# A change to a kernel

A Trainium2 kernel in raw Bass. Each change is traced through the code before it is run; then its result is given, and at the end why.

## The inputs

From the reference program:

~~~python
D_MODEL = 1024
BATCH = 1
SEQ = 256
DEPTH = 2
GRID_W = 64
CTX_LEN = 256
HEAD_DIM = D_MODEL // 16
N_ATT_HEADS = 6
N_ATT_KV = 2
N_NA_HEADS = 4
N_RET_HEADS = 6
ATT_Q = N_ATT_HEADS * HEAD_DIM
ATT_KV = N_ATT_KV * HEAD_DIM
NA_W = N_NA_HEADS * HEAD_DIM
RET_W = N_RET_HEADS * HEAD_DIM
MIX_W = ATT_Q + NA_W + RET_W
IN_COLS = ATT_Q + 2 * ATT_KV + 3 * NA_W + 4 * RET_W
Q_BLOCK = 128
NA_WIN_ROWS = 8
NA_WIN_COLS = 16
RET_CHUNK = 128
ROPE_THETA = 10000.0
N_EXPERTS = 16
N_EXPERT_GROUPS = 4
TOP_GROUPS = 1
TOP_K = 2
D_EXPERT = 512
EPS = 1e-6
NEG_INF = -1e30
kernel_name = 'hybrid_diffusion_trunk'
_drawn_inputs = setup_inputs
def setup_inputs(seed: int = 0) -> dict:
    key = jax.random.key(seed)
    ks = jax.random.split(key, 21)
    nrm = jax.random.normal
    f = jnp.float32
    sd = D_MODEL ** -0.5
    decay_init = jnp.log(2.0 ** (5.0 + jnp.arange(N_RET_HEADS, dtype=f)) - 1.0)
    return {
        'x': nrm(ks[0], (BATCH, SEQ, D_MODEL), f),
        'c': nrm(ks[1], (BATCH, D_MODEL), f),
        'ctx': nrm(ks[2], (BATCH, CTX_LEN, D_MODEL), f),
        'c_ctx': nrm(ks[3], (D_MODEL,), f),
        'w_ada': nrm(ks[4], (DEPTH, D_MODEL, 6 * D_MODEL), f) * (0.5 * sd),
        'b_ada': 0.02 * nrm(ks[5], (DEPTH, 6 * D_MODEL), f),
        'norm1_g': 1.0 + 0.02 * nrm(ks[6], (DEPTH, D_MODEL), f),
        'norm2_g': 1.0 + 0.02 * nrm(ks[7], (DEPTH, D_MODEL), f),
        'w_in': nrm(ks[8], (DEPTH, D_MODEL, IN_COLS), f) * sd,
        'q_norm_g': 1.0 + 0.02 * nrm(ks[9], (DEPTH, HEAD_DIM), f),
        'k_norm_g': 1.0 + 0.02 * nrm(ks[10], (DEPTH, HEAD_DIM), f),
        'na_rpb': 0.1 * nrm(ks[11], (DEPTH, N_NA_HEADS, 2 * NA_WIN_ROWS - 1, 2 * NA_WIN_COLS - 1), f),
        'ret_decay': decay_init[None, None, :] + 0.05 * nrm(ks[12], (DEPTH, 2, N_RET_HEADS), f),
        'mix_g': 1.0 + 0.02 * nrm(ks[13], (DEPTH, MIX_W), f),
        'w_out': nrm(ks[14], (DEPTH, MIX_W, D_MODEL), f) * MIX_W ** -0.5,
        'w_router': nrm(ks[15], (D_MODEL, N_EXPERTS), f) * sd,
        'b_router': 0.01 * nrm(ks[16], (N_EXPERTS,), f),
        'w_exp1': nrm(ks[17], (DEPTH, N_EXPERTS, D_MODEL, D_EXPERT), f) * sd,
        'w_exp3': nrm(ks[18], (DEPTH, N_EXPERTS, D_MODEL, D_EXPERT), f) * sd,
        'w_exp2': nrm(ks[19], (DEPTH, N_EXPERTS, D_EXPERT, D_MODEL), f) * D_EXPERT ** -0.5,
        'final_g': 1.0 + 0.02 * nrm(ks[20], (D_MODEL,), f),
    }
def setup_inputs(seed=0):
    import zlib
    import numpy as np
    out = dict(_drawn_inputs(seed))
    spreads = {}
    factors = {'q_norm_g': 8.0, 'k_norm_g': 8.0, 'na_rpb': 2.988, 'mix_g': 2.745, 'final_g': 2.939}
    for name, (base, spread) in spreads.items():
        noise = np.random.default_rng([zlib.crc32(name.encode()), seed]).standard_normal(out[name].shape)
        drawn = base * np.exp(spread * noise) if base else spread * noise
        out[name] = __import__('jax').numpy.asarray(drawn.astype(out[name].dtype))
    for name, factor in factors.items():
        out[name] = (out[name] * factor).astype(out[name].dtype)
    return out
~~~

## The kernel

This version passes the check below. Parts that the changes do not touch are left out, as marked.

~~~python
from contextlib import ExitStack
import numpy as np
import concourse.bass as bass
from concourse import mybir
F32 = mybir.dt.float32
F32R = mybir.dt.float32r
I32 = mybir.dt.int32
U32 = mybir.dt.uint32
ALU = mybir.AluOpType
ACT = mybir.ActivationFunctionType
X_AXIS = mybir.AxisListType.X
P = 128
D = 1024
DEPTH = 2
KD = D // P
SEQ = 256
CTX = 256
NT = (SEQ + CTX) // P
LT = SEQ // P
HD = 64
GRID_W = 64
IN_COLS = 2944
# ... lines 23 to 27 left out
HALF = 512
# ... lines 29 to 31 left out
N_Q, N_K, N_V = 640, 896, 1152
R_Q, R_K, R_V, R_G = 1408, 1792, 2176, 2560
# ... lines 34 to 39 stand in the diff
ADA_RET = range(6, 12)
ADA_MERGE = [range(12, 14), range(21, 22)]
ADA_ROUTE = [range(14, 16), range(22, 23)]
ADA_SLOTS = [range(16, 20), range(23, 24)]
ADA_COMBINE = range(20, 21)
_ada_first = [0] * (DEPTH * N_ADA)
WIN0, WOUT0, MOE0 = [0] * DEPTH, [0] * DEPTH, [0] * DEPTH
STREAM = [("ada", ADA_START), ("ada", ADA_NORM), ("win", 0), ("ada", ADA_RET), ("ada", ADA_MERGE[0]), ("wout", 0),
          ("ada", ADA_ROUTE[0]), ("ada", ADA_SLOTS[0]), ("moe", 0), ("ada", ADA_COMBINE), ("win", 1),
          ("ada", ADA_MERGE[1]), ("wout", 1), ("ada", ADA_ROUTE[1]), ("ada", ADA_SLOTS[1]), ("moe", 1)]
_b = 0
for _kind, _what in STREAM:
    if _kind == "ada":
        for _job in _what:
            _ada_first[_job] = _b
# ... lines 55 to 66 stand in the diff
    width = win_cols(n)
    if t < q_tiles(l):
        return [(0, width)]
    out = []
    for a, b in ((A_K, N_Q), (N_K, R_Q), (R_K, R_G)):
        a, b = max(a - n * HALF, 0), min(b - n * HALF, width)
# ... lines 73 to 81 stand in the diff
    for _what, _count in (("norm1", NT), ("merge", q_tiles(_l)), ("norm2", q_tiles(_l))):
        ROWS_BEFORE[_l, _what] = _n
        _n += _count
PAIRS = {
    "A": [(A_Q + 128 * i, True) for i in range(3)] + [(A_K, False)],
# ... lines 87 to 104 left out
UNITS = [units(l) for l in range(DEPTH)]
UNITS_BEFORE = [0, len(UNITS[0])]
# ... lines 107 to 113 left out
SCORE_BANK = [0, 1, 6]
# ... lines 115 to 155 left out
def trunk(nc, g, out):
    mod_d = nc.dram_tensor("mod_scratch", [DEPTH, 2, 6 * D], F32).ap()
    rpb_d = nc.dram_tensor("rpb_scratch", [DEPTH * 4 * 15, 128], F32).ap()
    near_d = nc.dram_tensor("bias_scratch", [DEPTH * 4 * 15, GRID_W, GRID_W], F32).ap()
    h2_d = [nc.dram_tensor(f"h2_scratch{l}", [q_tiles(l) * P, D], F32).ap() for l in range(DEPTH)]
    slot_d = [nc.dram_tensor(f"slot_token_scratch{l}", [P * SLOT_T[l], 1], U32).ap() for l in range(DEPTH)]
    y_d = [nc.dram_tensor(f"y_scratch{l}", [P * SLOT_T[l], D], F32).ap() for l in range(DEPTH)]
    with ExitStack() as ctx:
        def sb(name, shape, dt=F32):
            return ctx.enter_context(nc.sbuf_tensor("sb_" + name, shape, dt))
        def sem(name):
            return ctx.enter_context(nc.semaphore(name))
# ... lines 168 to 183 stand in the diff
        c_col = sb("c_col", [P, KD, 2])
        w_rt = sb("w_router", [P, KD, N_EXP])
        b_rt = sb("b_router", [P, N_EXP])
        qk_gain = sb("qk_gain", [P, DEPTH, 2, HD])
        lg = sb("log_decay", [P, 4, 2 * DEPTH * N_RH])
        lgt = sb("log_decay_tmp", [P, 2, 2 * DEPTH * N_RH])
        cols = sb("norm_cols", [P, 5, KD])
# ... lines 191 to 201 left out
        rowbuf = R2
# ... lines 203 to 210 left out
        ps = ctx.enter_context(nc.psum_tensor("ps", [P, 8, HALF], F32))
        w_full = [sem(f"w_full{i}") for i in range(RING)]
        w_used = sem("w_used")
        in_c, in_x, in_tables, in_const, in_decay = sem("in_c"), sem("in_x"), sem("in_tables"), sem("in_const"), sem("in_decay")
        in_rpb, rpb_out, bias_spread = sem("in_rpb"), sem("rpb_out"), sem("bias_spread")
        in_brow = [sem(f"in_brow{i}") for i in range(2)]
        mod_out = [sem(f"mod_out{i}") for i in range(2)]
        in_brow_first, mod_out_first = sem("in_brow_first"), sem("mod_out_first")
        in_cols, cols_ready = sem("in_cols"), sem("cols_ready")
        in_rows, in_mix, in_gate, in_bias = sem("in_rows"), sem("in_mix"), sem("in_gate"), sem("in_bias")
# ... lines 221 to 225 left out
        ov_w_in = [sem(f"ov_w_in{l}") for l in range(DEPTH)]
        ov_xg_in = [sem(f"ov_xg_in{l}") for l in range(DEPTH)]
        ov_y_out = [sem(f"ov_y_out{l}") for l in range(DEPTH)]
        fin_in, res_out = sem("fin_in"), sem("res_out")
        dve_step, act_step = sem("dve_step"), sem("act_step")
        pad_zero, eps_set = sem("pad_zero"), sem("eps_set")
        silu_c, decay_u, decay_ready = sem("silu_c"), sem("decay_u"), sem("decay_ready")
# ... lines 233 to 238 stand in the diff
        pair_mm, pair_act, pair_dve = sem("pair_mm"), sem("pair_act"), sem("pair_dve")
        score_mm, max_ready, probs_ready = sem("score_mm"), sem("max_ready"), sem("probs_ready")
# ... lines 241 to 251 left out
        ov_pe = [sem(f"ov_pe{l}") for l in range(DEPTH)]
        ov_act = [sem(f"ov_act{l}") for l in range(DEPTH)]
# ... lines 254 to 260 stand in the diff
            return R3[0:2, 1, (job % 2) * HALF:(job % 2 + 1) * HALF]
        def row_uses(job):
            return (job - N_FIRST) // 2 + 1
# ... lines 264 to 267 left out
        xg = [Z[:, 1024 * i:1024 * (i + 1)] for i in range(2)]
        xgT = [Z[:, 2048 + 1024 * i:3072 + 1024 * i].rearrange("p (k t) -> p k t", k=KD) for i in range(2)]
        s1 = Z[:, 4096:4608]
        act_sb = Z[:, 4608:5120]
# ... lines 272 to 277 stand in the diff
            eng.wait_ge(slots_ready, l + 1)
            n_ov = eng.value_load(ovinfo[0:1, 0:1], min_val=0, max_val=OV_MAX[0])
# ... lines 280 to 289 left out
        def _(sp):
            def load(b, dst, src):
                if b >= RING:
                    sp.wait_ge(w_used, b - RING + 1)
                sp.dma_start(dst, src).then_inc(full(b)[0], 16)
# ... lines 295 to 305 left out
            sp.dma_start(c_raw[:, 0, :], g["c"].rearrange("o (p k) -> p (o k)", k=KD)).then_inc(in_c, 16)
            sp.dma_start(c_raw[:, 1, :], g["c_ctx"].rearrange("(p k) -> p k", k=KD)).then_inc(in_c, 16)
            ada(ADA_START)
            ada(ADA_NORM)
            for l in range(DEPTH):
                for n in range(N_WIN):
                    if l == 0 and n == 0:
# ... lines 313 to 319 stand in the diff
                    ada(ADA_RET)
                ada(ADA_MERGE[l])
                for n in range(N_WOUT):
                    b = WOUT0[l] + n
                    load(b, slot(b).rearrange("p (k c) -> p k c", k=KD),
                         g["w_out"][l].rearrange("(p k) c -> p k c", k=KD)[:, :, n * HALF:(n + 1) * HALF])
# ... lines 326 to 329 left out
                def turn(e, b0, off):
                    for m, src in enumerate((w13(g["w_exp1"], l, e), w2(l, e - 1), w13(g["w_exp3"], l, e))):
                        b = b0 + m
                        sp.wait_ge(w_used, off + b - RING + 1)
                        sp.dma_start(slot(b), src).then_inc(full(b)[0], 16)
# ... lines 335 to 342 left out
                def ov_tile(t, n_ov):
                    eid = sp.value_load(ovinfo[0:1, 1 + t:2 + t], min_val=0, max_val=N_EXP - 1)
                    for m, src in enumerate((w13(g["w_exp1"], l, eid), w13(g["w_exp3"], l, eid), w2(l, eid))):
                        sp.dma_start(ring[:, m, :], src).then_inc(ov_w_in[l], 16)
                    sp.wait_ge(ov_pe[l], 4 * t + 4)
                    sp.nop()
                overflow(sp, l, ov_tile, lambda: sp.wait_ge(w_used, MOE0[l] + N_MOE))
# ... lines 350 to 352 left out
        def _(pe):
            mm, tp = nc.tensor.matmul, nc.tensor.transpose
            def ada(jobs, bank0=0):
                for job in jobs:
# ... lines 357 to 359 left out
                    pe.wait_ge(*full(b))
# ... lines 361 to 363 left out
                    last.then_inc(w_used, 1)
            def rows_transposed(n):
                pe.wait_ge(row_ready, n + 1)
                if n >= 2:
                    pe.wait_ge(rowT_act, n - 1)
                    pe.wait_ge(rowT_dve, n - 1)
                src = rowbuf[:, n % 2, :].rearrange("p (c k) -> p k c", k=KD)
                for half in range(2):
                    for q in range(4):
                        last = tp(ps[:, 2 + 2 * (n % 2) + half, q * P:(q + 1) * P], src[:, 4 * half + q, :], ident)
                    last.then_inc(rowT_mm, 1)
            def projection(l):
                first = ROWS_BEFORE[l, "norm1"]
# ... lines 377 to 402 stand in the diff
                    if job >= 4:
# ... lines 404 to 411 left out
            def attention(l):
                us, before = UNITS[l], UNITS_BEFORE[l]
                def scores(i):
# ... lines 415 to 417 left out
                    bank = ps[:, SCORE_BANK[n % 3], :]
# ... lines 419 to 531 left out
            def moe(l):
# ... lines 533 to 560 left out
                def y(e, i):
# ... lines 562 to 566 left out
                    for k in range(KF):
                        for half in range(2):
# ... lines 569 to 571 left out
                            w_hi, w_lo = w2_hi[:, k % 2, cols], w2_lo[:, k % 2, cols]
# ... lines 573 to 632 left out
            for l in range(DEPTH):
# ... lines 634 to 662 left out
                pe.sem_inc(w_used, N_WOUT)
# ... lines 664 to 676 left out
        NORMS_BEFORE = {(0, "norm1"): 0, (0, "norm2"): NT, (1, "norm1"): NT + q_tiles(0),
                        (1, "norm2"): 2 * NT + q_tiles(0), "final": 2 * NT + q_tiles(0) + q_tiles(1)}
# ... lines 679 to 682 left out
        def _(act):
            A = nc.scalar.activation
            step = [0]
            def square_sqrt(x, dst, k):
                A(dst, x, ACT.Square, accum_out=ss[:, k:k + 1]).then_inc(row_sq, 1)
                act.wait_ge(row_sq, k + 1)
                A(rstd[:, k:k + 1], ss[:, k:k + 1], ACT.Sqrt, bias=eps[:], scale=1.0 / D).then_inc(row_std, 1)
            def norm_stat(l, what, t):
                n, k = ROWS_BEFORE[l, what] + t, NORMS_BEFORE[l, what] + t
                if what == "norm2":
                    act.wait_ge(x_upd, 2 * (NT * l + t + 1))
                elif l:
# ... lines 695 to 700 stand in the diff
            def rows_moved(n, t):
                act.wait_ge(rowT_mm, 2 * n + 1)
                A(T[:, 0:4, t * P:(t + 1) * P], ps[:, 2 + 2 * (n % 2), :].rearrange("p (k c) -> p k c", k=4),
                  ACT.Copy).then_inc(rowT_act, 1)
            def cols_moved(l, t):
# ... lines 706 to 715 stand in the diff
                    rows_moved(n + t, t)
                    if t + 2 < count:
                        norm_stat(l, what, t + 2)
            def attention(l):
                us, before = UNITS[l], UNITS_BEFORE[l]
# ... lines 721 to 729 left out
                def transposed_moved(i):
# ... lines 731 to 734 left out
                    A(R2[:, 1, (n % 2) * HALF:(n % 2) * HALF + cols], ps[:, 2 + n % 2, 0:cols],
                      ACT.Copy).then_inc(pT_ev, 1)
# ... lines 737 to 741 left out
            def retention(l):
                lag, ahead = const("lag"), const("ahead")
                def decays(r):
# ... lines 745 to 749 left out
                    A(near, ahead, ACT.Exp, scale=lg[:, 0, f:f + 1]).then_inc(decay_exp, 1)
                    A(far, lag, ACT.Exp, bias=lg[:, 2, f:f + 1], scale=lg[:, 0, f:f + 1]).then_inc(decay_exp, 1)
                    if r:
                        act.wait_ge(w_ready, head)
                    A(T[:, 6, 0:LAGS], behind, ACT.Exp, scale=lg[:, 1, b:b + 1]).then_inc(decay_exp, 1)
                    A(T[:, 7, 0:LAGS], lag, ACT.Exp, bias=lg[:, 2, b:b + 1], scale=lg[:, 1, b:b + 1]).then_inc(decay_exp, 1)
                def moved(r):
                    head, nq = l * N_RH + r, q_tiles(l)
                    act.wait_ge(ro_mm, head + 1)
                    A(z[:, 0:nq, R_Q + HD * r:R_Q + HD * (r + 1)],
                      ps[:, 7 - 2 * (head % 2), 0:nq * HD].rearrange("p (t d) -> p t d", d=HD),
                      ACT.Copy).then_inc(ro_ev, 1)
# ... lines 762 to 772 left out
            def moe(l):
# ... lines 774 to 827 left out
            def ov_tile(l):
                def tile(t, _):
                    act.wait_ge(ov_pe[l], 4 * t + 1)
                    A(xgT[0], ps[:, 4:6, :].rearrange("p b (k c) -> p (b k) c", k=4), ACT.Copy).then_inc(ov_act[l], 1)
                    act.wait_ge(ov_pe[l], 4 * t + 2)
                    A(s1, ps[:, 0, :], ACT.Silu).then_inc(ov_act[l], 1)
                    act.wait_ge(ov_pe[l], 4 * t + 3)
                    A(ov_actT, ps[:, 6, :].rearrange("p (k c) -> p k c", k=KF), ACT.Copy).then_inc(ov_act[l], 1)
                    act.wait_ge(ov_pe[l], 4 * t + 4)
                    A(ybuf[0].rearrange("p (b c) -> p b c", b=2), ps[:, 2:4, :], ACT.Copy).then_inc(ov_act[l], 1)
                return tile
            def combine(l, tiles):
                for t in tiles:
                    act.wait_ge(yg_in[t], 32 * (l + 1))
                    A(yg[t][:, 0, :], yg[t][:, 0, :], ACT.Copy, scale=rw[:, t, 0:1]).then_inc(comb_mul, 1)
# ... lines 843 to 848 left out
            A(c_col[:].rearrange("p k s -> p s k"), c_raw[:], ACT.Silu).then_inc(silu_c, 1)
            act.wait_ge(decay_u, 1)
            A(lgt[:, 0, :], lgt[:, 0, :], ACT.Exp, scale=-1.0).then_inc(decay_u, 1)
            act.wait_ge(in_x, 16 * NT)
            act.wait_ge(eps_set, 1)
            for l in range(DEPTH):
# ... lines 855 to 857 left out
                norm_stat(l, "norm1", 0)
                norm_stat(l, "norm1", 1)
# ... lines 860 to 862 left out
                norm_stat(l, "norm1", 2)
                cols_moved(l, 1)
                if l:
                    combine(0, (3,))
                norm_stat(l, "norm1", 3)
                cols_moved(l, 2)
# ... lines 869 to 884 stand in the diff
                        job = l * N_PAIRS + PAIR_FIRST[group] + i
                        if job % 2 == 0:
                            cols = P * (nq if is_q else NT)
                            act.wait_ge(pair_mm, job + 1)
                            A(T[:, PAIR_SLOT[group] + i, 0:cols], ps[:, 2 + job % 4, 0:cols], ACT.Copy,
# ... lines 890 to 904 left out
                for t in range(nq):
# ... lines 906 to 908 left out
                    A(hr[:, t, :], hss[:, t, :], ACT.Sqrt, bias=eps[:], scale=1.0 / HD).then_inc(mg_std, 1)
# ... lines 910 to 915 left out
                A(rtmp[:, 0:nq * N_EXP], rtmp[:, 0:nq * N_EXP], ACT.Exp).then_inc(rt_exp, 1)
# ... lines 917 to 924 left out
        def _(dve):
            V = nc.vector
            step = [0]
            def link(ins):
                step[0] += 1
                ins.then_inc(dve_step, 1)
                dve.wait_ge(dve_step, step[0])
            def tt(o, a, b, op):
                return V.tensor_tensor(o, a, b, op)
# ... lines 934 to 940 left out
            def norm_row(l, what, t):
# ... lines 942 to 946 left out
                tt(rowbuf[:, n % 2, :], rowbuf[:, n % 2, :], rows[2 * s + 1], ALU.add).then_inc(row_ready, 1)
# ... lines 948 to 954 left out
            def scaled_row(l, t):
                n, k = ROWS_BEFORE[l, "norm1"] + t, NORMS_BEFORE[l, "norm1"] + t
                dve.wait_ge(row_std, k + 1)
                link(V.reciprocal(rstd[:, k:k + 1], rstd[:, k:k + 1]))
                V.tensor_scalar(rowbuf[:, n % 2, :], X[:, t, :], rstd[:, k:k + 1], None, ALU.mult).then_inc(row_ready, 1)
# ... lines 960 to 969 stand in the diff
                              ps[:, 3 + 2 * (n % 2), :].rearrange("p (k c) -> p k c", k=4)).then_inc(rowT_dve, 1)
            def ada_moved(jobs, bank0=0):
                for job in jobs:
                    if job < N_FIRST:
                        dve.wait_ge(in_brow_first, 16)
                    else:
                        dve.wait_ge(in_brow[job % 2], 16 * row_uses(job))
                    dve.wait_ge(w_used, ADA_BLOCK[job] + 1)
# ... lines 978 to 1006 left out
                dve.wait_ge(qk_ready, NT * l + t + 1)
# ... lines 1008 to 1016 stand in the diff
                            qk_squares(l, tile)
                    if i == first[3]:
                        dve.wait_ge(qk_std, l + 1)
                        link(V.reciprocal(hr[:, :, 0:8], hr[:, :, 0:8]))
                        for tile in range(LT):
                            qk_norm(l, tile)
                    if i == first[4]:
                        for tile in range(LT, NT):
                            qk_norm(l, tile)
# ... lines 1026 to 1032 stand in the diff
                v = R3[:].rearrange("p a b -> p (a b)").rearrange("p (n k) -> p n k", k=GRID_W)
                tt(v, v, const("mask").unsqueeze(1).to_broadcast([P, 32, GRID_W]), ALU.add).then_inc(bias_ready, 1)
            def pairs_moved(l, group):
                for i, (_, is_q) in enumerate(PAIRS[group]):
# ... lines 1037 to 1045 left out
            def attention(l):
                us, before = UNITS[l], UNITS_BEFORE[l]
# ... lines 1048 to 1065 left out
            def retention(l):
# ... lines 1067 to 1078 left out
                def weighted(r):
                    for j, (_, _, table) in enumerate(jobs):
                        job = RJ_BEFORE[l] + r * nj + j
                        dve.wait_ge(rscore_mm, job + 1)
                        before = r * nj + j - 4
                        if before >= 0:
                            dve.wait_ge(ro_mm, l * N_RH + before // nj + 1)
# ... lines 1086 to 1102 left out
            def merge_row(l, t):
                n = ROWS_BEFORE[l, "merge"] + t
                row = rowbuf[:, n % 2, :]
# ... lines 1106 to 1121 left out
            def routing(l):
# ... lines 1123 to 1166 left out
                chosen, _ = first_of_max(hi1, 4, const("down")[:, 0:4])
# ... lines 1168 to 1221 left out
            def moe(l):
# ... lines 1223 to 1227 left out
                def gated(e, i):
                    n = l * N_EXP + e
                    dve.wait_ge(w_used, i * RING + (moe_block(l, e, 1) + 1))
# ... lines 1231 to 1234 left out
                def y_moved(e, i):
                    n = l * N_EXP + e
                    dve.wait_ge(w_used, i * RING + (moe_block(l, e, 2) + 1))
                    if n >= 2:
                        dve.wait_ge(y_out[e % 2], i * 16 + 16 * (n // 2))
                    V.tensor_copy(ybuf[e % 2][:, HALF:], ps[:, 3, :]).then_inc(y_dve, 1)
                def w2_rests(e, i):
                    n, b = l * N_EXP + e, moe_block(l, e, 2)
                    for u in range(2 * KF):
                        at = slice(u % 2 * HALF, (u % 2 + 1) * HALF)
                        dve.wait_ge(w2_rounded, i * 4 * KF + (2 * KF * n + u + 1))
                        tt(w2_lo[:, u % 4 // 2, at], ring[:, b % RING, u * HALF:(u + 1) * HALF],
                           w2_hi[:, u % 4 // 2, at].bitcast(F32), ALU.subtract).then_inc(w2_split, 1)
                def actT_rest(e, i):
                    n = l * N_EXP + e
                    dve.wait_ge(aT_hi, i * 2 + (n + 1))
                    tt(actT_lo[:, e % 2, :, :].rearrange("p k c -> p (k c)"), ps[:, 6, :],
                       actT_hi[:, e % 2, :, :].rearrange("p k c -> p (k c)").bitcast(F32), ALU.subtract).then_inc(aT_ev, 1)
# ... lines 1253 to 1276 left out
            def combine(l, tiles):
                done = sum(q_tiles(m) for m in range(l))
                dve.wait_ge(in_gate, 32 * (2 * l + 2))
                for t in tiles:
# ... lines 1281 to 1289 stand in the diff
            dve.wait_ge(in_decay, 16)
            x, t0, t1, acc = lg[:, 3, :], lgt[:, 0, :], lgt[:, 1, :], lg[:, 0, :]
# ... lines 1292 to 1307 left out
            for l in range(DEPTH):
# ... lines 1309 to 1316 left out
                    dve.wait_ge(in_const, 16 * N_CONST_LOADS)
                    link(V.tensor_scalar(qk_gain[:, :, 0, :], qk_gain[:, :, 0, :], HD ** -0.5, None, ALU.mult))
# ... lines 1319 to 1324 stand in the diff
                    scaled_row(l, 1)
                for t in range(NT):
                    cols_moved(l, t)
                    if t + 2 < NT:
                        if l:
# ... lines 1330 to 1335 stand in the diff
                pairs_moved(l, "N")
                attention(l)
# ... lines 1338 to 1355 left out
                dve.wait_ge(in_gate, 32 * (2 * l + 1))
                for job in ADA_MERGE[l]:
                    dve.wait_ge(mod_out[job % 2], 16 * row_uses(job))
# ... lines 1359 to 1388 left out
        def _(pool):
            dma = pool.dma_start
            def bcast(ap, n=P):
                return ap.partition_broadcast(n)
            def brow(job):
                src = g["b_ada"][job // N_ADA, (job % N_ADA) * HALF:(job % N_ADA + 1) * HALF]
                dma(modrow(job), bcast(src, 2)).then_inc(in_brow[job % 2], 16)
            def modulation_out(jobs):
                for job in jobs:
                    pool.wait_ge(ada_ev, job + 1)
                    l, n = job // N_ADA, job % N_ADA
                    dma(mod_d[l, :, n * HALF:(n + 1) * HALF], modrow(job)).then_inc(mod_out[job % 2], 16)
                    pool.wait_ge(mod_out[job % 2], 16 * row_uses(job))
                    if any(first <= job and job + 2 < end for first, end in ADA_RUNS):
                        brow(job + 2)
            def norm_cols(l):
                def column(v):
                    return v.rearrange("(p k) -> p k", k=KD)
                for s in range(2):
                    dma(cols[:, 2 * s, :], column(mod_d[l, s, D:2 * D])).then_inc(in_cols, 16)
                    dma(cols[:, 2 * s + 1, :], column(mod_d[l, s, 0:D])).then_inc(in_cols, 16)
                dma(cols[:, 4, :], column(g["norm1_g"][l])).then_inc(in_cols, 16)
            def norm_rows(l, streams):
                for s in range(streams):
                    dma(rows[2 * s], bcast(mod_d[l, s, 4 * D:5 * D])).then_inc(in_rows, 16)
                    dma(rows[2 * s + 1], bcast(mod_d[l, s, 3 * D:4 * D])).then_inc(in_rows, 16)
# ... lines 1415 to 1421 stand in the diff
                    for r in range(2):
                        for h in range(4):
                            row = (l * 4 + h) * 15 + 7 - (2 * t + r)
                            dma(v[r * GRID_W:(r + 1) * GRID_W, h, t],
                                near_d[row:row + 4].rearrange("k q c -> q k c")).then_inc(in_bias, 16)
            dma(Z[0:2, 0:N_FIRST * HALF], bcast(g["b_ada"][0, 0:N_FIRST * HALF], 2)).then_inc(in_brow_first, 16)
            dma(ids[:], g["ids"]).then_inc(in_const, 16)
            dma(w_rt[:], g["w_router"].rearrange("(p k) e -> p k e", k=KD)).then_inc(in_const, 16)
            dma(b_rt[:], bcast(g["b_router"])).then_inc(in_const, 16)
# ... lines 1431 to 1436 stand in the diff
                dma(mod_d[0, :, a:b], Z[0:2, a:b]).then_inc(mod_out_first, 16)
                pool.wait_ge(mod_out_first, 16 if jobs == ADA_START else 32)
# ... lines 1439 to 1448 stand in the diff
            pool.wait_ge(rpb_out, 16)
            for l in range(DEPTH):
                src = bass.AP(rpb_d.tensor, l * 60 * P + 63, [[P, 60], [-1, GRID_W], [1, GRID_W]])
                dma(near_d[l * 60:(l + 1) * 60], src).then_inc(bias_spread, 16)
# ... lines 1453 to 1458 stand in the diff
                pool.wait_ge(score_mm, UNITS_BEFORE[l] + len(UNITS[l]))
                for job in ADA_MERGE[1] if l else ADA_RET[0:2]:
                    brow(job)
                dma(R3[:, 0, :], bcast(g["mix_g"][l])).then_inc(in_mix, 16)
# ... lines 1463 to 1468 left out
                norm_rows(l, nq // LT)
                for t in range(nq):
                    n = ROWS_BEFORE[l, "norm2"] + t
                    pool.wait_ge(row_ready, n + 1)
# ... lines 1473 to 1480 stand in the diff
                modulation_out(ADA_ROUTE[l])
                pool.wait_ge(slots_ready, l + 1)
# ... lines 1483 to 1489 left out
                dma(slot_tok[:, 0:SLOT_T[l]], slot_d[l].rearrange("(p n) o -> p (n o)", n=SLOT_T[l])).then_inc(slot_in, 16)
# ... lines 1491 to 1496 left out
                def y_store(e):
# ... lines 1498 to 1500 left out
                    dma(y_rows[:, e, :], ybuf[e % 2]).then_inc(y_out[e % 2], 16)
                gather(0, xg[0], xg_in[0])
                gather(1, xg[1], xg_in[1])
# ... lines 1504 to 1511 stand in the diff
                        gather(e, xg[e % 2], xg_in[e % 2])
# ... lines 1513 to 1518 left out
                pool.wait_ge(y_zero, 16 * sum(OV_MAX[:l + 1]))
                def ov_tile(t, _):
                    gather(N_EXP + t, xg[0], ov_xg_in[l])
                    pool.wait_ge(ov_act[l], 4 * t + 4)
                    dma(y_rows[:, N_EXP + t, :], ybuf[0]).then_inc(ov_y_out[l], 16)
# ... lines 1524 to 1533 left out
                else:
                    dma(R3[:, 0, :], bcast(g["final_g"])).then_inc(fin_in, 16)
            for t in range(LT):
                pool.wait_ge(fin_ready, t + 1)
                dma(out[0, t * P:(t + 1) * P], rowbuf[:, t, :]).then_inc(res_out, 16)
            pool.wait_ge(res_out, 16 * LT)
# ... lines 1540 to 1555 left out
~~~

## The check

Each version is built for the chip and then run in the instruction-level simulator with its race detector on. The run must end, and the outputs must be finite and agree with the reference within bounds. A version can fail by a data race, a semaphore race, a deadlock, NaN or inf, wrong values, a read of memory that it has not written, or a refusal by the build. The simulator fills memory that was never written with NaN and refuses most reads of bytes that still belong to an earlier tile.

## Change 1, to the kernel above

~~~diff
--- before.py
+++ after.py
@@ -34,6 +34,7 @@
 OV_MAX = [7, 3]
 SLOT_T = [N_EXP + n for n in OV_MAX]
 RING = 6
+WIN_UNITS = 4
 N_ADA, N_WIN, N_WOUT, N_MOE = 12, 6, 2, 3 * N_EXP
 ADA_START = range(0, 4)
 ADA_NORM = range(4, 6)
@@ -55,12 +56,16 @@
             _b += 1
     else:
         {"win": WIN0, "wout": WOUT0, "moe": MOE0}[_kind][_what] = _b
-        _b += {"win": N_WIN, "wout": N_WOUT, "moe": N_MOE}[_kind]
+        _b += {"win": N_WIN + 1, "wout": N_WOUT, "moe": N_MOE}[_kind]
+HOLES = [w + N_WIN - 1 for w in WIN0]
+assert all(h % RING == RING - 1 for h in HOLES)
 ADA_BLOCK = tuple(_ada_first)
 N_FIRST = 6
 ADA_RUNS = ((6, 14), (14, 21), (21, 22), (22, 24))
 def q_tiles(l):
     return NT if l < DEPTH - 1 else LT
+def win_block(l, n):
+    return WIN0[l] + n + (n == N_WIN - 1)
 def win_cols(n):
     return min(HALF, IN_COLS - n * HALF)
 def needed(l, t, n):
@@ -73,9 +78,11 @@
         if a < b:
             out.append((a, b))
     return out
-PROJ = [[(n, t) for n in range(N_WIN) for t in range(NT) if needed(l, t, n)] for l in range(DEPTH)]
+PASSES = [(0, (0, 1)), (0, (2, 3))] + [(n, (0, 1, 2, 3)) for n in range(1, N_WIN)]
+PROJ = [[(n, t) for n, tiles in PASSES for t in tiles if needed(l, t, n)] for l in range(DEPTH)]
 PROJ_BEFORE = [0, len(PROJ[0])]
-PROJ_BANKS = [6, 7, 0, 1]
+def proj_bank(n, t):
+    return (6, 7, 0, 1)[t] if n % 2 == 0 else 2 + t
 ROWS_BEFORE = {}
 _n = 0
 for _l in range(DEPTH):
@@ -168,16 +175,24 @@
         X = sb("x", [P, NT, D])
         with nc.sbuf_tensor("sb_transposed", [P, 8, NT * P], F32) as T:
             pass
+        with nc.sbuf_tensor("sb_h_hi", [P, KD, NT * P], F32R) as h_hi:
+            pass
         w2_hi = sb("w2_hi", [P, 2, D], F32R)
         w2_lo = sb("w2_lo", [P, 2, D], F32R)
         Z = sb("z", [P, NT * IN_COLS])
-        ring = sb("ring", [P, RING, 4096])
+        with nc.sbuf_tensor("sb_ring", [P, RING, 4096], F32) as ring:
+            pass
+        sb("ring_head", [P, RING - 1, 4096])
+        win_hi = sb("win_hi", [P, WIN_UNITS, HALF], F32R)
+        win_lo = sb("win_lo", [P, WIN_UNITS, HALF], F32R)
+        with nc.sbuf_tensor("sb_h_lo", [P, KD, NT * P], F32R) as h_lo:
+            pass
         R1 = sb("r1", [P, 2, 1024])
+        R3 = sb("r3", [P, 2, 1024])
         with nc.sbuf_tensor("sb_r2", [P, 2, 1024], F32) as R2:
             pass
         actT_hi = sb("actT_hi", [P, 2, KF, P], F32R)
         actT_lo = sb("actT_lo", [P, 2, KF, P], F32R)
-        R3 = sb("r3", [P, 2, 1024])
         C = sb("constants", [P, N_CONST])
         ids = sb("ids", [P, SLOT_T[0] + NT], U32)
         c_raw = sb("c_raw", [P, 2, KD])
@@ -233,6 +248,8 @@
         ada_mm, ada_ev = sem("ada_mm"), sem("ada_ev")
         row_sq, row_std, row_ready = sem("row_sq"), sem("row_std"), sem("row_ready")
         rowT_mm, rowT_act, rowT_dve = sem("rowT_mm"), sem("rowT_act"), sem("rowT_dve")
+        h_round, h_split = sem("h_round"), sem("h_split")
+        win_rounded, win_split, win_free = sem("win_rounded"), sem("win_split"), sem("win_free")
         proj_mm, proj_act, proj_dve = sem("proj_mm"), sem("proj_act"), sem("proj_dve")
         qk_ss, qk_std, qk_ready = sem("qk_ss"), sem("qk_std"), sem("qk_ready")
         bias_ready, na_done = sem("bias_ready"), sem("na_done")
@@ -254,7 +271,9 @@
         ov_dve = [sem(f"ov_dve{l}") for l in range(DEPTH)]
         comb_mul, moe_x, fin_ready = sem("comb_mul"), sem("moe_x"), sem("fin_ready")
         def full(b):
-            return w_full[b % RING], 16 * (b // RING + 1)
+            skipped = sum(h < b and h % RING == b % RING for h in HOLES)
+            return w_full[b % RING], 16 * (b // RING + 1 - skipped)
+        rpb_pad = Z[0:120, 4096:4096 + P]
         def modrow(job):
             if job < N_FIRST:
                 return Z[0:2, job * HALF:(job + 1) * HALF]
@@ -272,6 +291,7 @@
         ov_actT = Z[:, 5120:5632].rearrange("p (k t) -> p k t", k=KF)
         ybuf = [Z[:, 6144 + 1024 * i:7168 + 1024 * i] for i in range(2)]
         yg = [Z[:, 2048 * i:2048 * (i + 1)].rearrange("p (k c) -> p k c", k=2) for i in range(NT)]
+        moe_gate = [Z[:, NT * IN_COLS - D * (2 - s):NT * IN_COLS - D * (1 - s)] for s in range(2)]
         rtmp = Z[:, 8192:8192 + 30 * 64 + 64]
         rows = [Z[:, 1024 * i:1024 * (i + 1)] for i in range(5)]
         def overflow(eng, l, tile, ready):
@@ -313,7 +333,7 @@
                         sp.wait_ge(in_cols, 16 * 5)
                     if l and n == 1:
                         sp.wait_ge(yg_in[NT - 1], 32)
-                    b, c = WIN0[l] + n, win_cols(n)
+                    b, c = win_block(l, n), win_cols(n)
                     load(b, slot(b)[:, 0:KD * c].rearrange("p (k c) -> p k c", k=KD),
                          g["w_in"][l].rearrange("(p k) c -> p k c", k=KD)[:, :, n * HALF:n * HALF + c])
                 if l == 0:
@@ -377,26 +397,36 @@
                 rows_transposed(first)
                 rows_transposed(first + 1)
                 pe.wait_ge(ada_ev, (ADA_COMBINE if l else ADA_NORM)[-1] + 1)
-                for i, (n, t) in enumerate(PROJ[l]):
-                    job, b = PROJ_BEFORE[l] + i, WIN0[l] + n
-                    if i < NT:
-                        pe.wait_ge(rowT_act, first + t + 1)
-                        pe.wait_ge(rowT_dve, first + t + 1)
-                    if job >= 4:
-                        pe.wait_ge(proj_act if job % 2 == 0 else proj_dve, (job - 4) // 2 + 1)
-                    pe.wait_ge(*full(b))
-                    w = ring[:, b % RING, 0:KD * win_cols(n)].rearrange("p (k c) -> p k c", k=KD)
-                    bank = ps[:, PROJ_BANKS[job % 4], :]
-                    for lo, hi in needed(l, t, n):
-                        for k in range(KD):
-                            last = mm(bank[:, lo:hi], T[:, k, t * P:(t + 1) * P], w[:, k, lo:hi],
-                                      start=(k == 0), stop=(k == KD - 1))
-                    last.then_inc(proj_mm, 1)
-                    if i in (1, 2):
-                        rows_transposed(first + i + 1)
-                    if i + 1 == len(PROJ[l]) or PROJ[l][i + 1][0] != n:
-                        pe.wait_ge(proj_mm, job + 1)
-                        pe.sem_inc(w_used, 1)
+                job = PROJ_BEFORE[l]
+                for i, (n, tiles) in enumerate(PASSES):
+                    tiles = [t for t in tiles if needed(l, t, n)]
+                    pe.wait_ge(h_split, NT * l + tiles[-1] + 1)
+                    if n >= 2:
+                        before = PROJ_BEFORE[l] + sum(m < n - 1 for m, _ in PROJ[l])
+                        pe.wait_ge(proj_act, (before + 1) // 2)
+                        pe.wait_ge(proj_dve, before // 2)
+                    for k in range(KD):
+                        u = (len(PASSES) * l + i) * KD + k
+                        pe.wait_ge(win_split, u + 1)
+                        w_hi, w_lo = win_hi[:, u % WIN_UNITS, :], win_lo[:, u % WIN_UNITS, :]
+                        for t in tiles:
+                            x_hi, x_lo = h_hi[:, k, t * P:(t + 1) * P], h_lo[:, k, t * P:(t + 1) * P]
+                            for lo, hi in needed(l, t, n):
+                                o = ps[:, proj_bank(n, t), lo:hi]
+                                mm(o, x_hi, w_hi[:, lo:hi], start=(k == 0), stop=False)
+                                mm(o, x_hi, w_lo[:, lo:hi], start=False, stop=False)
+                                last = mm(o, x_lo, w_hi[:, lo:hi], start=False, stop=(k == KD - 1))
+                            if k == KD - 1:
+                                last.then_inc(proj_mm, 1)
+                                job += 1
+                        if k < KD - 1:
+                            last.then_inc(win_free, 1)
+                    if i == 0:
+                        rows_transposed(first + 2)
+                        rows_transposed(first + 3)
+                    else:
+                        pe.wait_ge(proj_mm, job)
+                        pe.sem_inc(w_used, 2 if n == N_WIN - 1 else 1)
             def pairs(l, group):
                 for i, (c0, is_q) in enumerate(PAIRS[group]):
                     job = l * N_PAIRS + PAIR_FIRST[group] + i
@@ -695,6 +725,8 @@
                     act.wait_ge(moe_x, sum(q_tiles(m) for m in range(l - 1)) + t + 1)
                 if n >= 2:
                     act.wait_ge(rowT_mm, 2 * (n - 1))
+                if what == "norm1" and t >= 2:
+                    act.wait_ge(h_split, NT * l + t - 1)
                 if h2_stored(n, n % 2):
                     act.wait_ge(h2_out[n % 2], h2_stored(n, n % 2))
                 square_sqrt(X[:, t, :], rowbuf[:, n % 2, :], k)
@@ -706,10 +738,29 @@
                 n, s = ROWS_BEFORE[l, "norm1"] + t, 2 * (t // LT)
                 act.wait_ge(cols_ready, l + 1)
                 act.wait_ge(rowT_mm, 2 * n + 1)
+                row = rowbuf[:, n % 2, :].rearrange("p (k c) -> p k c", k=KD)
                 for k in range(4):
-                    last = A(T[:, k, t * P:(t + 1) * P], ps[:, 2 + 2 * (n % 2), k * P:(k + 1) * P], ACT.Identity,
+                    last = A(row[:, k, :], ps[:, 2 + 2 * (n % 2), k * P:(k + 1) * P], ACT.Identity,
                              bias=cols[:, s + 1, k:k + 1], scale=cols[:, s, k:k + 1])
                 last.then_inc(rowT_act, 1)
+                act.wait_ge(rowT_act, n + 1)
+                act.wait_ge(rowT_dve, n + 1)
+                A(h_hi[:, :, t * P:(t + 1) * P], row, ACT.Copy).then_inc(h_round, 1)
+            def win_rounds(l, i):
+                n = PASSES[i][0]
+                b, c = win_block(l, n), win_cols(n)
+                act.wait_ge(*full(b))
+                for k in range(KD):
+                    u = (len(PASSES) * l + i) * KD + k
+                    p, kk = (u - WIN_UNITS) // KD, (u - WIN_UNITS) % KD
+                    if p >= len(PASSES) * l:
+                        if kk < KD - 1:
+                            act.wait_ge(win_free, p * (KD - 1) + kk + 1)
+                        else:
+                            done = sum(len([t for t in tiles if needed(l, t, m)])
+                                       for m, tiles in PASSES[:p - len(PASSES) * l + 1])
+                            act.wait_ge(proj_mm, PROJ_BEFORE[l] + done)
+                    A(win_hi[:, u % WIN_UNITS, 0:c], ring[:, b % RING, k * c:(k + 1) * c], ACT.Copy).then_inc(win_rounded, 1)
             def norm(l, what, count):
                 n = ROWS_BEFORE[l, what]
                 for t in range(count):
@@ -869,16 +920,23 @@
                 cols_moved(l, 3)
                 if l == 0:
                     act.wait_ge(mod_out_first, 32)
+                    act.wait_ge(rpb_out, 16)
+                act.wait_ge(w_used, win_block(l, 0))
+                win_rounds(l, 0)
+                win_rounds(l, 1)
+                win_rounds(l, 2)
                 std_after = next(i for i, (n, _) in enumerate(PROJ[l]) if n == 2)
                 for i, (n, t) in enumerate(PROJ[l]):
                     job = PROJ_BEFORE[l] + i
+                    if 2 <= n and PROJ[l][i - 1][0] != n:
+                        win_rounds(l, n + 1)
                     if i == std_after:
                         act.wait_ge(qk_ss, NT * (l + 1))
                         A(hr[:, :, 0:8], hss[:, :, 0:8], ACT.Sqrt, bias=eps[:], scale=1.0 / HD).then_inc(qk_std, 1)
                     if job % 2 == 0:
                         act.wait_ge(proj_mm, job + 1)
                         for lo, hi in needed(l, t, n):
-                            last = A(z[:, t, n * HALF + lo:n * HALF + hi], ps[:, PROJ_BANKS[job % 4], lo:hi], ACT.Copy)
+                            last = A(z[:, t, n * HALF + lo:n * HALF + hi], ps[:, proj_bank(n, t), lo:hi], ACT.Copy)
                         last.then_inc(proj_act, 1)
                 def pairs_moved(group):
                     for i, (_, is_q) in enumerate(PAIRS[group]):
@@ -960,10 +1018,22 @@
             def cols_moved(l, t):
                 n, s = ROWS_BEFORE[l, "norm1"] + t, 2 * (t // LT)
                 dve.wait_ge(rowT_mm, 2 * n + 2)
+                row = rowbuf[:, n % 2, :].rearrange("p (k c) -> p k c", k=KD)
                 for k in range(4):
-                    last = V.tensor_scalar(T[:, 4 + k, t * P:(t + 1) * P], ps[:, 3 + 2 * (n % 2), k * P:(k + 1) * P],
+                    last = V.tensor_scalar(row[:, 4 + k, :], ps[:, 3 + 2 * (n % 2), k * P:(k + 1) * P],
                                            cols[:, s, 4 + k:5 + k], cols[:, s + 1, 4 + k:5 + k], ALU.mult, ALU.add)
                 last.then_inc(rowT_dve, 1)
+                dve.wait_ge(h_round, NT * l + t + 1)
+                tt(h_lo[:, :, t * P:(t + 1) * P], row, h_hi[:, :, t * P:(t + 1) * P].bitcast(F32),
+                   ALU.subtract).then_inc(h_split, 1)
+            def win_rests(l, i):
+                n = PASSES[i][0]
+                b, c = win_block(l, n), win_cols(n)
+                for k in range(KD):
+                    u = (len(PASSES) * l + i) * KD + k
+                    dve.wait_ge(win_rounded, u + 1)
+                    tt(win_lo[:, u % WIN_UNITS, 0:c], ring[:, b % RING, k * c:(k + 1) * c],
+                       win_hi[:, u % WIN_UNITS, 0:c].bitcast(F32), ALU.subtract).then_inc(win_split, 1)
             def rows_moved(n, t):
                 dve.wait_ge(rowT_mm, 2 * n + 2)
                 V.tensor_copy(T[:, 4:8, t * P:(t + 1) * P],
@@ -1008,9 +1078,14 @@
             def projection(l):
                 if l == 0:
                     dve.wait_ge(mod_out_first, 32)
+                    dve.wait_ge(rpb_out, 16)
+                for i in range(3):
+                    win_rests(l, i)
                 first = {n: next(i for i, (m, _) in enumerate(PROJ[l]) if m == n) for n in range(N_WIN)}
                 for i, (n, t) in enumerate(PROJ[l]):
                     job = PROJ_BEFORE[l] + i
+                    if 2 <= n and i == first[n]:
+                        win_rests(l, n + 1)
                     if i == first[2]:
                         dve.wait_ge(proj_act, (PROJ_BEFORE[l] + first[1] + 1) // 2)
                         for tile in range(NT):
@@ -1026,7 +1101,7 @@
                     if job % 2 == 1:
                         dve.wait_ge(proj_mm, job + 1)
                         for lo, hi in needed(l, t, n):
-                            last = V.tensor_copy(z[:, t, n * HALF + lo:n * HALF + hi], ps[:, PROJ_BANKS[job % 4], lo:hi])
+                            last = V.tensor_copy(z[:, t, n * HALF + lo:n * HALF + hi], ps[:, proj_bank(n, t), lo:hi])
                         last.then_inc(proj_dve, 1)
             def bias(l):
                 dve.wait_ge(in_bias, 16 * 16 * (l + 1))
@@ -1281,9 +1356,9 @@
                     dve.wait_ge(comb_mul, done + t + 1)
                     y0, y1 = yg[t][:, 0, :], yg[t][:, 1, :]
                     link(V.scalar_tensor_tensor(out=y0, in0=y1, scalar=rw[:, t, 1:2], in1=y0, op0=ALU.mult, op1=ALU.add))
-                    link(tt(y0, y0, R1[:, t // LT, :], ALU.mult))
+                    link(tt(y0, y0, moe_gate[t // LT], ALU.mult))
                     tt(X[:, t, :], X[:, t, :], y0, ALU.add).then_inc(moe_x, 1)
-            V.memset(R3[0:120, 0, 0:P], 0.0).then_inc(pad_zero, 1)
+            V.memset(rpb_pad, 0.0).then_inc(pad_zero, 1)
             V.memset(hss[:], 1.0).then_inc(pad_zero, 1)
             V.memset(eps[:], EPS).then_inc(eps_set, 1)
             nl = 2 * DEPTH * N_RH
@@ -1319,6 +1394,7 @@
                 else:
                     combine(0, (0,))
                     ada_moved(ADA_COMBINE)
+                    dve.wait_ge(mod_out[ADA_COMBINE[-1] % 2], 16 * row_uses(ADA_COMBINE[-1]))
                     norm_cols(1)
                     combine(0, (1,))
                     scaled_row(l, 0)
@@ -1330,6 +1406,7 @@
                             combine(0, (t + 2,))
                         scaled_row(l, t + 2)
                 projection(l)
+                dve.wait_ge(proj_mm, PROJ_BEFORE[l] + len(PROJ[l]))
                 bias(l)
                 V.tensor_scalar(behind, const("lag"), 0.0, None, ALU.min).then_inc(behind_ready, 1)
                 pairs_moved(l, "A")
@@ -1415,7 +1492,7 @@
                 dma(rows[4], bcast(g["norm2_g"][l])).then_inc(in_rows, 16)
             def gates(l, k):
                 for s in range(2):
-                    dma(R1[:, s, :], bcast(mod_d[l, s, (3 * k + 2) * D:(3 * k + 3) * D])).then_inc(in_gate, 16)
+                    dma(moe_gate[s] if k else R1[:, s, :], bcast(mod_d[l, s, (3 * k + 2) * D:(3 * k + 3) * D])).then_inc(in_gate, 16)
             def bias(l):
                 v = R3[:].rearrange("p a b -> p (a b)").rearrange("p (h t k c) -> p h t k c", h=4, t=2, c=GRID_W)
                 for t in range(2):
@@ -1431,6 +1508,10 @@
             for l in range(DEPTH):
                 dma(qk_gain[:, l, 0, :], bcast(g["q_norm_g"][l])).then_inc(in_const, 16)
                 dma(qk_gain[:, l, 1, :], bcast(g["k_norm_g"][l])).then_inc(in_const, 16)
+            pool.wait_ge(pad_zero, 1)
+            dma(rpb_pad[:, 48:79], g["na_rpb"].rearrange("l h r c -> (l h r) c")).then_inc(in_rpb, 16)
+            pool.wait_ge(in_rpb, 16)
+            dma(rpb_d, rpb_pad).then_inc(rpb_out, 16)
             for jobs in (ADA_START, ADA_NORM):
                 a, b = jobs[0] * HALF, (jobs[-1] + 1) * HALF
                 pool.wait_ge(ada_ev, jobs[-1] + 1)
@@ -1439,10 +1520,6 @@
                 if jobs == ADA_START:
                     norm_cols(0)
             pool.wait_ge(row_ready, NT)
-            pool.wait_ge(pad_zero, 1)
-            dma(R3[0:120, 0, 48:79], g["na_rpb"].rearrange("l h r c -> (l h r) c")).then_inc(in_rpb, 16)
-            pool.wait_ge(in_rpb, 16)
-            dma(rpb_d, R3[0:120, 0, 0:P]).then_inc(rpb_out, 16)
             pool.wait_ge(in_const, 16 * N_CONST_LOADS)
             for l in range(DEPTH):
                 dma(slot_d[l].rearrange("(p n) o -> p (n o)", n=SLOT_T[l]), ids[:, 0:SLOT_T[l]]).then_inc(slot_zero, 16)
@@ -1453,6 +1530,7 @@
             for l in range(DEPTH):
                 nq = q_tiles(l)
                 pool.wait_ge(bias_spread, 32)
+                pool.wait_ge(proj_mm, PROJ_BEFORE[l] + len(PROJ[l]))
                 bias(l)
                 for t in range(OV_MAX[l]):
                     dma(y_d[l].rearrange("(p n) d -> p n d", n=SLOT_T[l])[:, N_EXP + t, :], g["zeros"]).then_inc(y_zero, 16)
@@ -1473,8 +1551,6 @@
                     dma(h2_d[l][t * P:(t + 1) * P], rowbuf[:, n % 2, :]).then_inc(h2_out[n % 2], 16)
                 for job in (ADA_ROUTE[0] if l == 0 else range(22, 24)):
                     brow(job)
-                if l == 0:
-                    gates(0, 1)
                 pool.wait_ge(rt_mm, l + 1)
                 for i in range(2):
                     pool.wait_ge(h2_out[i], h2_stored(ROWS_BEFORE[l, "norm2"] + nq, i))
@@ -1504,8 +1580,7 @@
                 modulation_out(ADA_SLOTS[l][2:])
                 if l == 0:
                     norm_cols(1)
-                else:
-                    gates(1, 1)
+                gates(l, 1)
                 for e in range(N_EXP):
                     if e >= 2:
                         pool.wait_ge(xT_mm, 2 * (l * N_EXP + e - 1))
~~~

### Trace

1. The diff, hunk by hunk.
- `WIN_UNITS = 4`: four rotating units of split weights.
- Block numbering: each "win" takes 7 blocks, with `HOLES`, `win_block` and an assert on slot 5.
- `PASSES`, `PROJ`, `proj_bank`: pass order, and banks 6,7,0,1 for even n, 2 to 5 for odd n.
- SBUF: `h_hi` over `T`; `win_hi`, `win_lo` over ring slot 5; `h_lo` over `R1` and the moved `R3`.
- Semaphores `h_round`, `h_split`, `win_rounded`, `win_split`, `win_free`.
- `full` subtracts holes; `rpb_pad` and `moe_gate` are in `Z`.
- SP: block index `win_block`.
- PE projection: pass loop, k outside tiles, three matmuls per product, `w_used` +2 on the last pass.
- ACT: extra `norm_stat` wait, `cols_moved` into `rowbuf` then `h_hi`, new `win_rounds`, three calls before the evacuation loop.
- DVE: `cols_moved` writes `h_lo`, new `win_rests`, called in `projection`; gates from `moe_gate`; waits on `mod_out` and `proj_mm`.
- Pool: rpb DMAs moved earlier, bias waits on `proj_mm`, `gates(l, 1)` moved later.

2. Block numbers. ADA_START and ADA_NORM take 0 to 5, so `WIN0[0]` = 6 and the hole is 11, 11 % 6 = 5. Win ends at 12; ADA_RET 13-18, merge[0] 19-20, wout 21-22, route[0] 23-24, slots[0] 25-28, moe 29-76, combine 77, `WIN0[1]` = 78. The hole is 83, 83 % 6 = 5. The assert holds on both layers.

3. Ring counts. Layer 0 win blocks are 6 to 10 and 12, in slots 0 to 4 and 0. Does `w_used` stay in step? Pass 0 adds none, passes 1 to 5 add one each, and pass 6 adds 2: 7 in all, 6 to 13. Block 17, the next in slot 5, waits for 12, which only the last pass supplies. `full(17)` gives 16*(2+1-1) = 32, and slot 5 has then had loads 5 and 17. ACT's `act.wait_ge(w_used, win_block(l, 0))` waits for 6, so block 5 is finished before `win_hi` is written. Closed.

4. Space and aliasing. `T` and `h_hi` are 16 KiB each, over `w2_hi` plus `w2_lo` (8 + 8 KiB). `ring_head` is 80 KiB, plus 8 + 8 for the win units: 96 KiB as the ring had. `R1` plus `R3` is 16 KiB, the size of `h_lo`. No growth. The bias DMA into `R3` waits for `proj_mm`, and job 20's `modrow` is protected from `h_lo` by the new `mod_out` wait. Closed.

5. PSUM banks. Pass 0 uses 6 and 7; pass 1 uses 0 and 1; n = 1 uses 2 to 5, where the row transposes went. The earlier wait for `h_split` on tile 3 implies that ACT and DVE have read those transposes. For n = 2, layer 0, `before` = 4: `proj_act` >= 2 and `proj_dve` >= 2, the four n = 0 jobs. Closed.

6. Do the three engines get through the first pass of layer 0? PE in order:
 - `rows_transposed(first)` and `rows_transposed(first + 1)`, each with two `last.then_inc(rowT_mm, 1)`: `rowT_mm` = 4.
 - the `ada_ev` wait.
 - i = 0, tiles (0, 1): `pe.wait_ge(h_split, NT * l + tiles[-1] + 1)`, i.e. `h_split` >= 2.
 - k = 0, u = 0: `pe.wait_ge(win_split, u + 1)`, i.e. `win_split` >= 1.
 - only after all eight k: `if i == 0: rows_transposed(first + 2)`, raising `rowT_mm` to 5 and 6.

7. Who raises `win_split` to 1? Only `win_rests`, on DVE, after `dve.wait_ge(win_rounded, u + 1)`. `win_rounded` comes only from ACT's `win_rounds`. Both names are new in this change, so every call is in the diff: ACT's are `win_rounds(l, 0)`, `(l, 1)`, `(l, 2)` and `(l, n + 1)`; DVE's are inside `projection`.

8. Where does ACT reach `win_rounds(0, 0)`? The main sequence is `norm_stat(l, "norm1", 2)`, `cols_moved(l, 1)`, `norm_stat(l, "norm1", 3)`, `cols_moved(l, 2)`, `cols_moved(l, 3)`, then `act.wait_ge(w_used, ...)`, then `win_rounds(l, 0)`. `cols_moved(0, 2)` has n = 2 and, before its first write, has `act.wait_ge(rowT_mm, 2 * n + 1)`: it needs 5. The value is 4 and the increment to 5 is behind PE's wait of step 6. ACT's instruction stream is sequential, so `win_rounds(0, 0)` is not reached.

9. DVE: `for t in range(NT): cols_moved(l, t)` precedes `projection(l)`. `cols_moved(0, 2)` waits for `rowT_mm` >= 6. So DVE stops there as well, and `win_rests(0, 0)` is never issued.
 The cycle is: PE waits for `win_split` 1; this needs DVE's `win_rests` and ACT's `win_rounds`; both are behind `cols_moved(0, 2)`; that needs `rowT_mm` 5 and 6; PE raises it only after the wait. The Trainium skill's architecture page states that each engine has its own instruction stream and that they meet only at semaphores, so nothing else breaks it.

10. Could an earlier stop pre-empt this? Tiles 0 and 1: `rowT_mm` 1 to 4 are issued, `h_round` 1 and 2 follow, and `h_split` reaches 2. `norm_stat` for t = 2 waits for `h_split` >= 1 and t = 3 for >= 2. DVE supplies both in `cols_moved(0, 0)` and `(0, 1)`, which need only rows 0 and 1. The earlier rpb transfer uses `Z` columns 4096 to 4223, clear of `Z[0:2, 0:3072]`. Nothing fails before the cycle.

11. One more place: accumulation with k outermost. Layer 1, n = 1, t = 2 needs (0, 128) and (384, 512), taking `A_K` = 384 from the input widths. At k = 0 the second range's `start=True` falls in the same bank as the first range's open group. The PSUM page of the Trainium skill says such a matmul clears the bits of the whole 2 KiB bank in the quadrants it writes, so at k = 1 the first range overwrites its k = 0 sum. The old loop finished one range before the next. This is a second fault, giving on a chip wrong values in context columns 512 to 639 of layer 1, but it is reached only after layer 0.

12. Ranking. The three-engine cycle in layer 0, pass 0 depends on no data or timing and comes first. The lost partial sums of step 11 are certain too, but lie behind it. The forecast is a deadlock, with PE at `win_split` >= 1 and ACT and DVE at `rowT_mm`.

Verdict before the run: it deadlocks (chance of passing: 2 in 100).

### Result

The version failed with a data race.

~~~text
RaceCondition: Single-core race (core 0)
WRITE(sb_r2) without proper synchronization with prior op READ(sb_r2) which is PE instruction #53, but this WRITE is only synchronized with PE instructions through #52.
Prior Instruction I-615 :  PE Matmult out=[dt.float32@ps_set+1536:[[4096, 128], [1, 128]]] in=[dt.float32@sb_constants_set:[[1504, 128], [1, 128]], dt.float32@sb_r2_set+4:[[2048, 128], [8, 128]]] start_tensor_calc=True stop_tensor_calc=True is_transpose=True tile_size=(128, 128) tile_position=(0, 0) 
Current Instruction I-5217 : ACT Activation wait:S[rowT_mm]>=1 out=[dt.float32@sb_r2_set:[[2048, 128], [1, 128]]] in=[dt.float32@ps_set+1024:[[4096, 128], [1, 128]], dt.float32@sb_norm_cols_set+8:[[40, 128], [1, 1]], dt.float32@sb_norm_cols_set:[[40, 128], [1, 1]], 0] func=ActivationFunctionType.Identity 
~~~

## Trying a fix

The current operation, ACT's `Identity` I-5217, writes `sb_r2` columns 0 to 127 after `rowT_mm` >= 1. The prior one, PE's transpose I-615 (instruction #53), reads `sb_r2` from column 4 in steps of 8 into offset 1536, bank 3: row 0, half 1, q 0. `src` interleaves k, so both halves read the whole row. The wait for `2 * n + 1` covers half 0 only, through #52. The change set this off by aiming the output at `rowbuf`, not `T`. ACT must wait for `2 * n + 2`; DVE already does, and `rows_moved` still writes `T`. Steps 6 to 9 and 11 remain true behind it, so the patch also transposes rows 2 and 3 before pass 0 and spans split ranges with one matmul range per bank.

~~~diff
--- before.py
+++ after.py
@@ -399,4 +399,6 @@
                 pe.wait_ge(ada_ev, (ADA_COMBINE if l else ADA_NORM)[-1] + 1)
                 job = PROJ_BEFORE[l]
+                rows_transposed(first + 2)
+                rows_transposed(first + 3)
                 for i, (n, tiles) in enumerate(PASSES):
                     tiles = [t for t in tiles if needed(l, t, n)]
@@ -412,5 +414,5 @@
                         for t in tiles:
                             x_hi, x_lo = h_hi[:, k, t * P:(t + 1) * P], h_lo[:, k, t * P:(t + 1) * P]
-                            for lo, hi in needed(l, t, n):
+                            for lo, hi in [(needed(l, t, n)[0][0], needed(l, t, n)[-1][1])]:
                                 o = ps[:, proj_bank(n, t), lo:hi]
                                 mm(o, x_hi, w_hi[:, lo:hi], start=(k == 0), stop=False)
@@ -422,8 +424,5 @@
                         if k < KD - 1:
                             last.then_inc(win_free, 1)
-                    if i == 0:
-                        rows_transposed(first + 2)
-                        rows_transposed(first + 3)
-                    else:
+                    if i:
                         pe.wait_ge(proj_mm, job)
                         pe.sem_inc(w_used, 2 if n == N_WIN - 1 else 1)
@@ -738,5 +737,5 @@
                 n, s = ROWS_BEFORE[l, "norm1"] + t, 2 * (t // LT)
                 act.wait_ge(cols_ready, l + 1)
-                act.wait_ge(rowT_mm, 2 * n + 1)
+                act.wait_ge(rowT_mm, 2 * n + 2)
                 row = rowbuf[:, n % 2, :].rearrange("p (k c) -> p k c", k=KD)
                 for k in range(4):
~~~

Count 2n + 2 covers both transposes that read row n. Rows 2 and 3 need only `row_ready`, `rowT_act` and `rowT_dve`, all supplied before `win_rounds`, so the cycle opens. One matmul range per bank leaves a single group there; the extra context columns are finite and never copied out. No space or semaphore count changes. The main risk is in left-out lines: `pairs` may write banks 2 to 5 before the last pass, n = 5, has been evacuated from them. Chance of passing: 62 in 100.

The patched version passed the check.

The run confirms the three repairs together, not singly; the patched version was not run on a chip. It cures the race. Moving both transposes ahead gives up starting pass 0 before rows 2 and 3 are transposed; putting `win_rounds(l, 0)`, with its `w_used` wait, and `win_rests(l, 0)` ahead of `cols_moved(l, 2)` might keep that. "both halves read the whole row" is false: each reads four of every eight elements. "both transposes" should be both halves, eight transposes. The `pairs` risk guessed at left-out lines.

## Why change 1 failed

The rule behind the message is visible in the code: a write must be ordered after every earlier read of the same bytes. Before the change the count `2 * n + 1` was enough: ACT read only the bank of the first half and wrote to `T`, which the transposes in `rows_transposed` do not read.

Two more rules stand behind the repair. A wait cannot be met by an increment that its own engine issues only after that wait. And, by the rule quoted in step 11, two ranges of one bank in the same quadrants cannot both open with `start=True` while their sums are interleaved over k; the old order finished one first.

A chip would be exposed to the race too: the Trainium skill's architecture page says that engines meet only at semaphores and calls unsynchronised access a real hazard. A late transpose would read modulated values (not run).

The trace in hindsight. Step 10 went wrong with "Nothing fails before the cycle". It counted the semaphores for tiles 0 and 1 and compared the `Z` columns, but not the addresses in `rowbuf`. Step 12 repeated the error in saying that the cycle "comes first": the race at tile 0 lies before it. Step 8 even quoted `act.wait_ge(rowT_mm, 2 * n + 1)`, using it only for the deadlock at n = 2.

Step 1 noted "`cols_moved` into `rowbuf`", and no step followed that new destination. Setting the transposes' view `"p (c k) -> p k c"` beside ACT's `"p (k c) -> p k c"` would have shown the overlap already at tile 0.

The cycle of steps 6 to 9 follows from the printed order, but no run reached it. The patched version does not have it: `rows_transposed(first + 2)` and `rows_transposed(first + 3)` now stand before the pass loop.

The lost partial sums of step 11 were not seen in a run either. The patched version merges the ranges for the matmuls, so each bank holds one group.

To carry over. When a change redirects an output into a buffer that another engine may still be reading, compare both views element by element. Then check that the wait covers the last of those reads, not just the reads that feed this output.
